# A change to a kernel

A Trainium2 kernel in raw Bass. Each change is traced through the code before it is run; then its result is given, and at the end why.

## The inputs

From the reference program:

~~~python
D_MODEL = 1024
BATCH = 1
SEQ = 512
DEPTH = 1
D_MIX = D_MODEL
ATTN_WIDTH = D_MIX // 2
SSM_WIDTH = D_MIX - ATTN_WIDTH
QK_NOPE_DIM = 128
QK_ROPE_DIM = 64
V_HEAD_DIM = 128
N_ATTN_HEADS = ATTN_WIDTH // V_HEAD_DIM
Q_RANK = D_MODEL // 4
KV_RANK = D_MODEL // 8
ROPE_THETA = 10000.0
Q_BLOCK = 128
SSM_GROUP_CH = 16
SSM_GROUPS = SSM_WIDTH // SSM_GROUP_CH
SSM_STATE = 64
DT_MIN = 1e-3
DT_MAX = 1e-1
EPS = 1e-6
SPLITS = (Q_RANK, KV_RANK, QK_ROPE_DIM, ATTN_WIDTH, SSM_WIDTH, SSM_WIDTH)
D_IN = sum(SPLITS)
DEPTH_2 = 2
HEAD_DIM = 64
N_NSA_HEADS = 8
N_NSA_KV = 2
NSA_GROUP = N_NSA_HEADS // N_NSA_KV
N_FOX_HEADS = 8
MIX_WIDTH = (N_NSA_HEADS + N_FOX_HEADS) * HEAD_DIM
N_BRANCH = 3
CMP_LEN = 32
CMP_STRIDE = 16
CMP_HIDDEN = 256
SEL_BLOCK = 64
SEL_TOPK = 16
WINDOW = 512
SEL_Q_BLOCK = 32
ROPE_THETA_2 = 500000.0
ROPE_DIMS = HEAD_DIM // 4
D_FF = 4 * D_MODEL
NORM_EPS = 1e-6
NEG_INF = -1e30
FORCED_SCORE = 1e4
NSA_Q_COLS = N_NSA_HEADS * HEAD_DIM
def setup_inputs(seed=0):
    out = dict(first_inputs(seed))
    for name, value in second_inputs(seed + 1).items():
        if name != "x":
            out[name + "_2"] = value
    return out
def setup_inputs(seed=0):
    import zlib
    import numpy as np
    out = dict(_drawn_inputs(seed))
    spreads = {}
    factors = {'s5_lam_re': 200.0,
     'b_glu': 8.0,
     'b_nsa_gate_2': 36.326,
     'cmp_pos_k_2': 8.0,
     'cmp_b1_k_2': 64.0,
     'cmp_b2_k_2': 200.0,
     'cmp_b1_v_2': 8.0,
     'cmp_b2_v_2': 6.528,
     's5_lam_im': 24.896,
     's5_log_dt': 26.168,
     's5_b_re': 34.376,
     's5_b_im': 34.432,
     's5_c_re': 34.008,
     's5_c_im': 34.472}
    for name, (base, spread) in spreads.items():
        noise = np.random.default_rng([zlib.crc32(name.encode()), seed]).standard_normal(out[name].shape)
        drawn = base * np.exp(spread * noise) if base else spread * noise
        out[name] = __import__('jax').numpy.asarray(drawn.astype(out[name].dtype))
    for name, factor in factors.items():
        out[name] = (out[name] * factor).astype(out[name].dtype)
    return out
~~~

## The kernel

This version passes the check below. Parts that the changes do not touch are left out, as marked.

~~~python
from contextlib import ExitStack
from collections import namedtuple
import numpy as np
import concourse.bass as bass
from concourse import mybir
F32 = mybir.dt.float32
F32R = mybir.dt.float32r
I32 = mybir.dt.int32
ALU = mybir.AluOpType
ACT = mybir.ActivationFunctionType
AX_X = mybir.AxisListType.X
P = 128
# ... lines 13 to 20 left out
G, CH, ST = 32, 16, 64
L = 8
NC = SEQ // L
NQ, GQ = 4, 8
SCALE1 = float(NOPE + ROPE1) ** -0.5
DEPTH = 2
HD = 64
# ... lines 28 to 45 left out
ROWS = 128
# ... lines 47 to 62 left out
def constants():
# ... lines 64 to 71 left out
    c2, s2 = rope_table_2()
    inv1 = np.float32(10000.0) ** (-np.arange(0, ROPE1, 2, dtype=np.float32) / np.float32(ROPE1))
    col = np.zeros((P, 8), np.float32)
    col[:, 0] = np.tile(inv1, 4)
    col[:, 1] = np.tile(np.repeat([-1.0, 1.0], 32), 2)
# ... lines 77 to 105 left out
DG = 2 * G
DQ = 2 * GQ
NK = L + 1
# ... lines 109 to 125 left out
def build(nc, a, out, first=True, second=True):
# ... lines 127 to 139 left out
    with ExitStack() as ctx:
        sem = namedtuple("Semaphores", names)(*[ctx.enter_context(nc.semaphore("s_" + n)) for n in names])
# ... lines 142 to 145 left out
        ps = [ctx.enter_context(nc.psum_tensor(f"ps{b}", [P, 512], F32)) for b in range(8)]
# ... lines 147 to 151 left out
        ident, swap2 = sb("ident", P), sb("swap2", P)
        tri, cos2, sin2 = sb("tri", SEQ), sb("cos2", SEQ), sb("sin2", SEQ)
        cmask, valid = sb("cmask", T, 32), sb("valid", T)
        rows, cols = sb("rows", P), sb("cols", ROWS)
# ... lines 156 to 168 left out
        BIGW = 28672
        at_BIG = nc.sbuf_base
        BIG = sb("BIG", BIGW)
# ... lines 172 to 212 left out
        R_NORM, R_B1, R_POS, R_B2K, R_BF = 19, 51, 59, 123, 125
# ... lines 214 to 326 left out
        def split_lo(eng, l, j):
            u, hi, lo, whole = parts_of(l, j)
            eng.wait_ge(sem.w_hi, NSPLIT * l + j + 1)
            if j == J_MLP or J_OUT <= j < J_MLP or l and j == 0:
                eng.wait_ge(sem.w_lo, NSPLIT * l + j)
            (nc.gpsimd if J_OUT <= j < J_MLP else nc.vector).tensor_tensor(lo, whole, hi.bitcast(F32), ALU.subtract).then_inc(sem.w_lo, 1)
# ... lines 333 to 340 left out
        def norm_squares(act, v, x_count):
            for t in range(T):
# ... lines 343 to 347 left out
                nc.scalar.activation(junk if v + V0 else BIG[:, 6144:6144 + D], X[:, t, :], ACT.Square, accum_out=ss[:, t:t + 1]).then_inc(sem.sq, 1)
        def norm_rstd(pool, v):
            for t in range(T):
# ... lines 351 to 353 left out
                pool_link(nc.gpsimd.tensor_scalar(ms[:, t:t + 1], ss[:, t:t + 1], 1.0 / D, EPS, ALU.mult, ALU.add))
# ... lines 355 to 360 left out
        def norm_transpose(pe, v, t):
            pe.wait_ge(sem.xn, T * v + t + 1)
            for half in range(2):
# ... lines 364 to 368 left out
                for k in range(4):
                    last = nc.tensor.transpose(ps[i % 4][:, P * k:P * k + P],
                                               xn[:, t % 2, 512 * half + P * k:512 * half + P * k + P], ident[:])
                last.then_inc(sem.xT, 1)
        def norm_evacuate(dve, v, t, chunked, low):
            g0 = R_PRE1 if chunked else R_NORM + 8 * (v + V0 - 1)
            for half in range(2):
                i = 2 * t + half
                dve.wait_ge(sem.xT, 8 * v + i + 1)
                gain = cols[:, g0 + 4 * half:g0 + 4 * half + 4]
                if chunked:
                    for k in range(4):
                        src = ps[i % 4][:, P * k:P * k + P].rearrange("p (c i) -> p i c", i=L)
                        dst = HT[:, 4 * half + k, :].rearrange("p (i c) -> p i c", i=L)[:, :, t * (P // L):(t + 1) * (P // L)]
                        last = nc.vector.tensor_scalar(dst, src, gain[:, k:k + 1], None, ALU.mult)
                else:
                    last = nc.vector.tensor_tensor(
                        low[0][:, 4 * half:4 * half + 4, P * t:P * t + P],
                        ps[i % 4][:].rearrange("p (k n) -> p k n", k=4),
                        gain[:, :, None].to_broadcast([P, 4, P]), ALU.mult)
# ... lines 389 to 396 left out
        def norm_lo(pool, v, low):
            for i in range(8):
                hi, lo, whole = norm_parts(low, i)
                pool.wait_ge(sem.x_hi, 8 * (v + V0 - 1) + i + 1)
                nc.gpsimd.tensor_tensor(lo, whole, hi.bitcast(F32), ALU.subtract).then_inc(sem.hT, 1)
# ... lines 402 to 420 left out
        def post_factor(pool, w, tile_half):
            last_e = {tile_half(e)[0]: e for e in range(8)}
            for t in range(T):
# ... lines 424 to 426 left out
                pool_link(nc.gpsimd.tensor_tensor(pms[:, t:t + 1], pss[:, t, 0:1], pss[:, t, 1:2], ALU.add))
                pool_link(nc.gpsimd.tensor_scalar(pms[:, t:t + 1], pms[:, t:t + 1], 1.0 / D, EPS, ALU.mult, ALU.add))
                nc.gpsimd.tensor_tensor(prstd[:, t:t + 1], pms[:, t:t + 1], neghalf[:, 0:1], ALU.pow)\
                    .then_inc(sem.post_rstd, 1)
        def post_add(dve, w, tile_half, first_bank=0, before=None):
            dve.wait_ge(sem.postgain_in, 16 * (w + 1))
            last_e = {tile_half(e)[0]: e for e in range(8)}
            def add(t):
                dve.wait_ge(sem.post_rstd, T * w + t + 1)
                dve.wait_ge(sem.post_y, 8 * w + last_e[t] + 1)
                nc.vector.scalar_tensor_tensor(X[:, t, :], Y[:, t, :], prstd[:, t:t + 1], X[:, t, :],
                                               ALU.mult, ALU.add).then_inc(sem.x_new, 1)
            waiting = []
            for e in range(8):
# ... lines 441 to 448 left out
                if len(waiting) > 1 or waiting and before:
                    add(waiting.pop(0))
            for t in waiting:
                add(t)
# ... lines 453 to 464 left out
        def dve_link(ins, eng=nc.vector):
            chains["dve"] += 1
            ins.then_inc(sem.dve_chain, 1)
            eng.wait_ge(sem.dve_chain, chains["dve"])
        def pool_link(ins, eng=nc.gpsimd):
            chains["pool"] += 1
            ins.then_inc(sem.pool_chain, 1)
            eng.wait_ge(sem.pool_chain, chains["pool"])
        def act_link(ins, eng=nc.scalar):
            chains["act"] += 1
            ins.then_inc(sem.act_chain, 1)
            eng.wait_ge(sem.act_chain, chains["act"])
        if first:
# ... lines 478 to 483 left out
            M3 = carve(13312, DQ, NK * CH)
            U8 = BIG[0:NC, 11264:11264 + G * P].rearrange("p (g n) -> p g n", g=G)
            M1 = carve(15616, DQ, L * CH)
            KT = BIG[0:CH, 11264:11264 + GQ * 240].rearrange("p (g n) -> p g n", g=GQ)
            TMP = BIG[:, 17664:17664 + 1152]
            TT = carve(18816, GQ, P)
            CC, SS_ = carve(19840, DQ, NC), carve(20864, DQ, NC)
            SA, SV = carve(21888, DQ, NC), carve(22912, DQ, NC)
            B1_, B2_ = carve(23936, DQ, CH), carve(24192, DQ, CH)
            BB, BW = carve(24448, DQ, CH), carve(24704, DQ, CH)
            C1_, C2_ = carve(24960, 2, P), carve(25216, 2, P)
            CN = carve(25472, 4, P)
# ... lines 496 to 501 stand in the diff
            LDT = BIG[:, 28176:28240]
            CRE, CIM = BIG[:, 28240:28304], BIG[:, 28304:28368]
            DT_ = BIG[0:CH, 28368:28400]
            DK = BIG[0:CH, 28400:28528].rearrange("p (g n) -> p g n", g=GQ)
            DECAY = BIG[:, 28528:28592]
            zss, zms, zrs = BIG[:, 28592:28594], BIG[:, 28594:28596], BIG[:, 28596:28604].rearrange("p (t n) -> p t n", n=2)
            QN, KN = carve(8192, H1, SEQ), carve(10240, H1, SEQ)
            QR, V1 = carve(12288, 2, SEQ), carve(13312, T, WIDE)
            COS1, SIN1 = BIG[:, 15360:15872], BIG[:, 15872:16384]
# ... lines 511 to 513 left out
            GTMP, BGLU = carve(24576, 2, WIDE), BIG[:, 25600:26112]
            ANG, ROT = carve(26112, 2, SEQ), carve(27136, 2, SEQ)
            POS = BIG[:, 24576:25088].bitcast(I32)
            JUNK1 = BIG[:, 28160:28672]
            KRT = ZT[:, 3, :]
            JUNK_Z = BIG[:, 6144:6144 + 256]
            col = sb("col", 8)
            rows1 = sb("rows1", P, parts=R_NORM)
            swap1, turn = sb("swap1", P), sb("turn", P)
            ass, ams, ars = sb("ass", 2, T), sb("ams", T), sb("ars", 2, T)
        def one_params_dma(act):
# ... lines 525 to 528 left out
            act.dma_start(LDT, a["s5_log_dt"].rearrange("a d g -> a (d g)").to_broadcast([P, DG])).then_inc(sem.par_in, 16)
            for dst, n in ((col, "c_col"), (swap1, "c_swap1"), (turn, "c_turn")):
                act.dma_start(dst[:], a[n]).then_inc(sem.par_in, 16)
            act.dma_start(DROW, a["s5_d"][0].rearrange("(g h) -> g h", h=CH)).then_inc(sem.par_in, 16)
        def one_bc_dma(act, q):
            if q:
                act.wait_ge(sem.b_bar, q)
                act.wait_ge(sem.cT_ps, q)
            gs_ = slice(GQ * q, GQ * q + GQ)
# ... lines 538 to 547 left out
        def one_pe(pe):
# ... lines 549 to 551 left out
            for i in range(2):
                nc.tensor.transpose(ps[6][:, DG * i:DG * i + DG], LAM[:, i, :], ident[0:DG, 0:DG])
            nc.tensor.transpose(ps[6][0:CH, P:P + G], DROW, ident[0:G, 0:G]).then_inc(sem.par_ps, 1)
# ... lines 555 to 559 left out
                                            start=(k == 0), stop=(k == KD - 1))
                last.then_inc(done, 1)
            for m in range(T):
                natural("u", m, m, 512, sem.u_ps)
            for m in range(T):
# ... lines 565 to 572 stand in the diff
                last.then_inc(sem.uT_ps, 1)
            for m in range(T):
                pe.wait_ge(sem.gs, m + 1)
                natural("za", m, m, 448, sem.za_ps)
            for m in range(T):
# ... lines 578 to 580 left out
                for k in range(4):
                    last = nc.tensor.transpose(ps[4 + m][:, P * k:P * k + P], ZN[:, m % 2, P * k:P * k + P], ident[:])
                last.then_inc(sem.znT_ps, 1)
            pe.wait_ge(sem.ga, T)
            pe.wait_ge(sem.znT, T)
            s5_pe_front(pe, 0)
            for q in range(NQ):
# ... lines 588 to 607 stand in the diff
            for b in range(4):
                for j in range(4):
                    last = nc.tensor.transpose(ps[b][:, P * j:P * j + P], M1[:, 4 * b + j, :], ident[:])
                last.then_inc(sem.m1T_ps, 1)
        def s5_pe_states(pe, q):
# ... lines 613 to 619 left out
            def by_minus_i(r):
                for d in range(2):
                    if r == 0:
                        pe.wait_ge(sem.st_sb, 2 * q + d + 1)
                    else:
                        pe.wait_ge(sem.state, 3 * q + d + 1)
                        pe.wait_ge(sem.turned, 4 * q + d + 1)
# ... lines 627 to 633 stand in the diff
                pe.wait_ge(sem.yp, 2 * q)
                pe.wait_ge(sem.y_sb, q)
            for b in range(2):
                for j in range(4):
                    g = 4 * b + j
                    lo = ps[4 + b][0:CH, P * j:P * j + P]
                    nc.tensor.matmul(lo, BB[:, GQ + g, :], M3[:, GQ + g, CH:NK * CH], start=True, stop=True)
                    nc.tensor.matmul(lo[:, P - CH:P], BB[:, g, :], M3[:, g, 0:CH], start=False, stop=True,
                                     skip_group_check=True)
                    last = nc.tensor.matmul(ps[6 + b][0:CH, 112 * j:112 * j + 112], BB[:, g, :], M3[:, g, CH:L * CH],
# ... lines 644 to 646 left out
        def s5_pe_outputs(pe, q):
            pe.wait_ge(sem.toep, 128 * (q + 1))
            pe.wait_ge(sem.state, 3 * q + 3)
            for g in range(GQ):
                y = ps[6][:, NC * g:NC * g + NC]
                nc.tensor.matmul(y, TT[:, g, :], UT[:, GQ * q + g, :], start=True, stop=True)
                nc.tensor.matmul(y[:, 1:NC], M3[:, g, CH:NK * CH], SV[:, g, 0:NC - 1], start=False, stop=True,
                                 skip_group_check=True)
                last = nc.tensor.matmul(y[:, 0:NC - 1], M3[:, GQ + g, 0:L * CH], SV[:, GQ + g, 0:NC - 1][:, ::-1],
                                        start=False, stop=True, skip_group_check=True)
            last.then_inc(sem.y_ps, 1)
        def s5_pe_turn(pe, q):
            pe.wait_ge(sem.y_sb, q + 1)
            for b in range(2):
                for j in range(4):
                    g = 4 * b + j
                    last = nc.tensor.transpose(ps[4 + b][0:NC, P * j:P * j + P], YS[:, NC * g:NC * g + NC], ident[:])
                last.then_inc(sem.yT_ps, 1)
        def glu_pe(pe):
            pe.wait_ge(sem.ge, 1)
            pe.wait_ge(sem.yp, 2 * NQ)
            pe.wait_ge(sem.y_sb, NQ)
            pe.wait_ge(sem.turned, 4 * NQ)
            for m in range(T):
                for k in range(4):
                    last = nc.tensor.transpose(ps[m][:, P * k:P * k + P], YG[:, m, P * k:P * k + P], ident[:])
# ... lines 673 to 712 left out
        def attention_pe(pe):
# ... lines 714 to 718 left out
            for u in range(NU1 + 4):
                if u < NU1:
# ... lines 721 to 723 left out
                    tok = slice(P * m, P * m + P)
# ... lines 725 to 729 left out
                if 0 <= w < NU1:
# ... lines 731 to 733 left out
                    for b in range(T):
                        last = nc.tensor.transpose(ps[3 + w % 2][:, P * b:P * b + P], PR1[:, w % 2, P * b:P * b + P], ident[:])
# ... lines 736 to 746 left out
        def mix_pe(pe):
            for i in range(8):
# ... lines 749 to 757 left out
                for k in range(4):
                    last = nc.tensor.transpose(ps[i][:, P * k:P * k + P], src[:, P * k:P * k + P], ident[:])
# ... lines 760 to 762 left out
        TT2 = nc.vector.tensor_tensor
        TS = nc.vector.tensor_scalar
        def reduce_angle(x, t1, t2):
            dve_link(TS(t1, x, 1.0 / TWO_PI, ROUND, ALU.mult, ALU.add))
            dve_link(TS(t1, t1, ROUND, None, ALU.subtract))
            for part in (PI2_A, PI2_B, PI2_C):
                dve_link(nc.vector.scalar_tensor_tensor(x, t1, -part, x, ALU.mult, ALU.add))
            dve_link(TS(t1, x, PI_SAFE, -PI_SAFE, ALU.min, ALU.max))
            dve_link(TS(t2, t1, -1.0, None, ALU.mult))
            dve_link(TT2(t2, t2, t1, ALU.max))
            return TS(t2, t2, -1.0, float(np.float32(np.pi / 2)), ALU.mult, ALU.add)
        def cmul(out_c, out_s, ac, as_, bc, bs, t1, t2):
            TT2(t1, as_, bs, ALU.mult)
            TT2(t2, as_, bc, ALU.mult)
            TT2(out_c, ac, bc, ALU.mult)
            dve_link(TT2(out_s, ac, bs, ALU.mult))
            TT2(out_c, out_c, t1, ALU.subtract)
            dve_link(TT2(out_s, out_s, t2, ALU.add))
        def one_params(dve):
# ... lines 782 to 784 left out
            TS(LR, ps[6][:, 0:DG], -1e-4, None, ALU.min)
# ... lines 786 to 792 left out
            dve.wait_ge(sem.amp, NK)
            dve_link(TT2(T1, CS_, EA[:, 1, :], ALU.mult))
            TT2(T2, SN, EA[:, 1, :], ALU.mult)
            dve_link(TS(T1, T1, 1.0, None, ALU.subtract))
# ... lines 797 to 800 left out
            dve_link(TT2(CRE, CRE, T2, ALU.add))
            dve_link(TT2(CIM, CIM, T1, ALU.subtract))
            dve_link(TT2(T1, LR, LR, ALU.mult))
            dve_link(TT2(DEN, LI, LI, ALU.mult))
            dve_link(TT2(DEN, DEN, T1, ALU.add))
# ... lines 806 to 808 left out
            dve_link(TS(CIM, CIM, col[:, 2:3], None, ALU.mult))
# ... lines 810 to 814 left out
            while n < L:
                b = lambda v: v[:, n:n + 1, :].to_broadcast([P, n, DG])
                t1, t2 = TMP[:, 0:n * DG].rearrange("p (n g) -> p n g", g=DG), TMP[:, 512:512 + n * DG].rearrange("p (n g) -> p n g", g=DG)
                cmul(UC[:, n + 1:2 * n + 1, :], US[:, n + 1:2 * n + 1, :], UC[:, 1:n + 1, :], US[:, 1:n + 1, :], b(UC), b(US), t1, t2)
                n *= 2
            TT2(AR, UC, EA, ALU.mult)
            dve_link(TT2(AI, US, EA, ALU.mult))
            nc.vector.tensor_copy(DECAY, EA[:, L, :])
            nc.vector.tensor_copy(WP[:, 0, 0, :], UC[:, L, :])
            dve_link(nc.vector.tensor_copy(WP[:, 1, 0, :], US[:, L, :]))
            for n in range(5):
                c, s = WP[:, 0, n, :], WP[:, 1, n, :]
                cmul(WP[:, 0, n + 1, :], WP[:, 1, n + 1, :], c, s, c, s, TMP[:, 0:DG], TMP[:, DG:2 * DG])
            nc.vector.tensor_copy(T1, T1).then_inc(sem.par, 1)
            dve.wait_ge(sem.par, 1)
        def by_group(v, q, d):
            return v[:, :, G * d + GQ * q:G * d + GQ * q + GQ].rearrange("p k g -> p g k")
        def s5_prepare(dve, q):
            def pg(v, width):
                w = v.rearrange("p (d g) -> p d g", d=2)[:, :, GQ * q:GQ * q + GQ]
                return w[:, :, :, None].to_broadcast([P, 2, GQ, width])
            four = lambda v: v.rearrange("p (d g) n -> p d g n", d=2)
# ... lines 837 to 840 left out
            for s in range(6):
                n = 2 ** s
                t = TMP[:, 0:DQ * n].rearrange("p (d g n) -> p d g n", d=2, n=n)
                t2 = four(SA)[:, :, :, 0:n]
                wc, ws = pg(WP[:, 0, s, :], n), pg(WP[:, 1, s, :], n)
                cmul(four(CC)[:, :, :, n:2 * n], four(SS_)[:, :, :, n:2 * n], four(CC)[:, :, :, 0:n], four(SS_)[:, :, :, 0:n],
                     wc, ws, t, t2)
# ... lines 848 to 850 left out
            t = TMP[:, 0:DQ * CH].rearrange("p (d g n) -> p d g n", d=2, n=CH)
            t2 = TMP[:, 512:512 + DQ * CH].rearrange("p (d g n) -> p d g n", d=2, n=CH)
            TT2(four(BB), pg(CRE, CH), four(B1_), ALU.mult)
            TT2(t, pg(CIM, CH), four(B2_), ALU.mult)
# ... lines 855 to 881 stand in the diff
            TS(C2_.rearrange("p a n -> p (a n)"), ps[7][:, 256:512], -1.0, None, ALU.mult).then_inc(sem.cT, 1)
            dve.wait_ge(sem.cT, q + 1)
# ... lines 884 to 906 stand in the diff
                dve.wait_ge(sem.st_sb, 2 * q + d + 1)
                TT2(flat(SV, d), flat(CC, d), flat(SA, d), ALU.mult)
                dve.wait_ge(sem.turn_ps, 4 * q + d + 1)
                dve_link(TT2(ps[2 + d][:], ps[2 + d][:], flat(SS_, d), ALU.mult))
                TT2(flat(SV, d), flat(SV, d), ps[2 + d][:], ALU.add).then_inc(sem.turned, 1)
                dve.wait_ge(sem.turned, 4 * q + d + 1)
            turn_back(0)
            for b in range(2):
                dve.wait_ge(sem.tap_ps, 2 * q + b + 1)
                r = slice(4 * b, 4 * b + 4)
                nc.vector.tensor_copy(KT[:, r, 0:P], ps[4 + b][0:CH, :].rearrange("p (g n) -> p g n", g=4))
                dve_link(nc.vector.tensor_copy(KT[:, r, P:P + 112], ps[6 + b][0:CH, 0:448].rearrange("p (g n) -> p g n", g=4)))
            dve_link(TT2(DK, ident[0:CH, None, 0:CH].to_broadcast([CH, GQ, CH]),
                         DT_[:, GQ * q:GQ * q + GQ, None].to_broadcast([CH, GQ, CH]), ALU.mult))
            TT2(KT[:, :, P - CH:P], KT[:, :, P - CH:P], DK, ALU.add).then_inc(sem.taps, 1)
            for d in range(2):
                if d:
                    turn_back(1)
                for g in range(GQ):
                    dg = G * d + GQ * q + g
                    last = nc.vector.tensor_tensor_scan(SA[:, GQ * d + g, :], DECAY[:, dg:dg + 1].to_broadcast([P, NC]),
                                                        SV[:, GQ * d + g, :], 0.0, ALU.mult, ALU.add)
                last.then_inc(sem.state, 1)
            for d in range(2):
                dve.wait_ge(sem.state, 3 * q + d + 1)
                dve.wait_ge(sem.turn_ps, 4 * q + d + 3)
                TT2(flat(SV, d), flat(CC, d), flat(SA, d), ALU.mult)
                dve_link(TT2(ps[2 + d][:], ps[2 + d][:], flat(SS_, d), ALU.mult))
                TT2(flat(SV, d), flat(SV, d), ps[2 + d][:], ALU.subtract).then_inc(sem.turned, 1)
                dve.wait_ge(sem.turned, 4 * q + d + 3)
            nc.vector.tensor_copy(DK[:, 0, 0:1], DK[:, 0, 0:1]).then_inc(sem.state, 1)
        def s5_outputs(dve, q):
            for b in range(2):
                dve.wait_ge(sem.yT_ps, 2 * q + b + 1)
                src = ps[4 + b][0:NC, :].rearrange("p (g m i n) -> p i m g n", g=4, m=T, i=2)
                for i in range(2):
                    c = CH * (GQ * q + 4 * b)
                    dst = YP[NC * i:NC * i + NC, :, c:c + 4 * CH].rearrange("p m (g n) -> p m g n", g=4)
                    last = nc.vector.tensor_copy(dst, src[:, i, :, :, :])
                last.then_inc(sem.yp, 1)
        def one_dve(dve):
            norm_dve(dve, 0, chunked=True)
# ... lines 949 to 957 stand in the diff
                    dve.wait_ge(sem.znT_ps, m - 1)
                z = ZN[:, m % 2, :]
                TS(z[:, 0:256], ps[m][:, 0:256], zrs[:, m, 0:1], None, ALU.mult)
                TS(z[:, 256:384], ps[m][:, 256:384], zrs[:, m, 1:2], None, ALU.mult)
                nc.vector.tensor_copy(z[:, 384:448], ps[m][:, 384:448])
                nc.vector.tensor_copy(z[:, 448:512], ps[m][:, 384:448]).then_inc(sem.zn, 1)
# ... lines 964 to 971 stand in the diff
                    s5_prepare(dve, q + 1)
                    s5_turn_c(dve, q + 1)
                    s5_taps_basis(dve, q + 1)
            s5_outputs(dve, NQ - 1)
# ... lines 976 to 980 left out
            dve_link(nc.vector.tensor_copy(ANG[:, 1, :].rearrange("p (i c) -> p i c", i=L), POS.rearrange("p (c i) -> p i c", i=L)))
            dve_link(TS(ang, ANG[:, 1, :], col[:, 0:1], None, ALU.mult))
            reduce_angle(ang, ROT[:, 0, :], ROT[:, 1, :]).then_inc(sem.angle, 1)
            dve.wait_ge(sem.trig, 2)
            TS(SIN1, SIN1, col[:, 1:2], None, ALU.mult).then_inc(sem.angle, 1)
            dve.wait_ge(sem.angle, 2)
            for m in range(T):
# ... lines 988 to 990 left out
                TT2(GTMP[:, m % 2, :], ps[4 + m][:], BGLU, ALU.add).then_inc(sem.glu_x, 1)
# ... lines 992 to 994 left out
            for r in range(3):
# ... lines 996 to 1000 left out
                TT2(raw, ROT[:, r % 2, :], ps[b][:], ALU.add).then_inc(sem.rope_done, 1)
# ... lines 1002 to 1005 left out
            for u in range(NU1 + 4):
# ... lines 1007 to 1018 left out
                if z >= 0 and z % 4 == 3:
# ... lines 1020 to 1024 left out
                    for m in range(T):
                        last = TS(O1[:, m, P * h:P * h + P], ps[5 + h % 2][:, P * m:P * m + P], r[:, m:m + 1], None, ALU.mult)
# ... lines 1027 to 1036 left out
        def mix1_copy(dve, i, m, row, k0):
            dve.wait_ge(sem.m1ix_ps, i + 1)
            dst = HT[:, k0:k0 + 4, :].rearrange("p k (c i) -> p k i c", i=L)[:, :, 2 * m:2 * m + 2, :]
            for k in range(4):
                last = TS(dst[:, k, :, :], ps[i][:, P * k:P * k + P].rearrange("p (i c) -> p i c", i=2),
                          cols[:, row + k:row + k + 1], None, ALU.mult)
            last.then_inc(sem.m1ix, 1)
        def znT_copy(dve, m):
            dve.wait_ge(sem.znT_ps, m + 1)
            src = ps[4 + m][:].rearrange("p (k n) -> p k n", k=4)
            TT2(ZT[:, 0:3, P * m:P * m + P], src[:, 0:3, :], cols[:, R_QN:R_QN + 3, None].to_broadcast([P, 3, P]), ALU.mult)
# ... lines 1048 to 1051 left out
        def one_act(act, post_gain, load_small):
# ... lines 1053 to 1058 left out
            for k in range(NK):
# ... lines 1060 to 1086 left out
            def turn_outputs(q):
                act.wait_ge(sem.y_ps, q + 1)
                nc.scalar.activation(YS, ps[6][:], ACT.Copy).then_inc(sem.y_sb, 1)
            for q in range(NQ):
                for b in range(4):
                    act.wait_ge(sem.m1T_ps, 4 * q + b + 1)
                    if b == 0:
                        act.wait_ge(sem.uT_ps, 4)
# ... lines 1095 to 1106 left out
                if q:
                    act.wait_ge(sem.y_ps, q)
                for i in range(L):
                    c = CH * (L - 1 - i)
                    act.dma_start(TT[CH * i:CH * i + CH, :, :], KT[:, :, c:c + P]).then_inc(sem.toep, 16)
            turn_outputs(NQ - 1)
            act.wait_ge(sem.yp, 2 * NQ)
            nc.scalar.activation(YG, YP, ACT.Gelu_apprx_tanh).then_inc(sem.ge, 1)
            act.wait_ge(sem.state, 3 * NQ)
            act.dma_start(POS, a["positions"].to_broadcast([P, SEQ])).then_inc(sem.pos_in, 16)
            act.dma_start(BGLU, a["b_glu"].to_broadcast([P, WIDE])).then_inc(sem.pos_in, 16)
# ... lines 1118 to 1145 left out
                                     accum_out=rs[:, u:u + 1]).then_inc(sem.a_exp, 1)
            for m in range(T):
                act.wait_ge(sem.a_o, H1)
                act.wait_ge(sem.mixer_sq, T + m)
                nc.scalar.activation(JUNK1, O1[:, m, :], ACT.Square, accum_out=ass[:, 1, m:m + 1]).then_inc(sem.mixer_sq, 1)
# ... lines 1151 to 1161 stand in the diff
                    pool_link(nc.gpsimd.tensor_scalar(ams[:, m:m + 1], ass[:, o, m:m + 1], 1.0 / WIDE, EPS, ALU.mult, ALU.add))
                    nc.gpsimd.tensor_tensor(ars[:, o, m:m + 1], ams[:, m:m + 1], neghalf[:, 0:1], ALU.pow).then_inc(sem.mixer_rstd, 1)
            post_factor(pool, 0, MIX)
        HEADS = [("sel", h) for h in range(NH)] + [("win", h) for h in range(NH)] + [("fox", h) for h in range(NH)]
        def q_of(kind, h, t):
            tok = slice(P * t, P * t + P)
# ... lines 1168 to 1184 left out
        def two_pe(pe, l):
# ... lines 1186 to 1192 left out
            def wide_product(bank, j, low, tok=slice(0, SEQ)):
# ... lines 1194 to 1239 left out
            def forget_transpose():
# ... lines 1241 to 1243 left out
                for t in range(T):
                    last = nc.tensor.transpose(ps[7][0:8, P * t:P * t + P], gf[:, t, NGATE:NGATE + 8], ident[:])
# ... lines 1246 to 1256 left out
            def cmp_transpose(t):
# ... lines 1258 to 1260 left out
                for g in range(KVG):
                    last = nc.tensor.transpose(ps[5][:, P * g:P * g + P], CP[:, g, :], ident[:])
# ... lines 1263 to 1311 left out
            for u in range(NU + LAG + 1):
# ... lines 1313 to 1330 left out
                if 0 <= w < NU:
# ... lines 1332 to 1336 left out
                    for b in range(w % 4 + 1):
                        last = nc.tensor.transpose(ps[3 + w % 2][:, P * b:P * b + P], PR[:, w % 4, P * b:P * b + P], ident[:])
# ... lines 1339 to 1416 left out
        def pt_wait(eng, l, u):
            if on_act(u):
                eng.wait_ge(sem.pT_act, N_ACT * l + ACT_BEFORE[u] + 1)
            else:
                eng.wait_ge(sem.pT_dve, (NU - N_ACT) * l + u - ACT_BEFORE[u] + 1)
# ... lines 1422 to 1552 left out
        def two_dve(dve, l):
# ... lines 1554 to 1558 left out
            def rotate(m):
# ... lines 1560 to 1562 left out
                if m < 2:
                    dst = (ksT, kwT)[m]
                    for g in range(KVG):
                        for o in range(2):
                            a_, b_ = slice(HD * g, HD * g + HD), slice(HD * o, HD * o + HD)
# ... lines 1568 to 1588 left out
            def cmp_softmax(t):
# ... lines 1590 to 1603 left out
                nc.vector.tensor_tensor(pv, pv, csum[:, :, None].to_broadcast([P, NH, 32]), ALU.mult).then_inc(sem.cs_p, 1)
# ... lines 1605 to 1613 left out
            nc.vector.tensor_tensor(gx[:], gf[:, :, 0:NGATE], gbias[:, l, None, :].to_broadcast([P, T, NGATE]), ALU.add)\
# ... lines 1615 to 1618 left out
            nc.vector.tensor_scalar(ffz[:], ps[7][0:8, :], cols[0:8, R_BF + l:R_BF + l + 1], None, ALU.add)\
                .then_inc(sem.ff_z, 1)
            dve.wait_ge(sem.gate_e, l + 1)
            dve_link(nc.vector.tensor_scalar(gx[:], gx[:], 1.0, None, ALU.add))
            nc.vector.reciprocal(gate[:], gx[:]).then_inc(sem.gate, 1)
            dve.wait_ge(sem.ff_part, 3 * l + 3)
            dve_link(nc.vector.scalar_tensor_tensor(ffz[:], ffz[:], 0.0, ffm[:], ALU.min, ALU.subtract))
            nc.vector.tensor_tensor_scan(ffc[:], ones[0:8, 0:1].to_broadcast([8, SEQ]), ffz[:], 0.0, ALU.mult, ALU.add).then_inc(sem.ff_cum, 1)
# ... lines 1627 to 1649 left out
            for u in range(NU + LAG + 2):
                if u < NU:
# ... lines 1652 to 1656 left out
                    nc.vector.tensor_tensor_reduce(s_bank(u)[:, 0:w], s_bank(u)[:, 0:w], tri[:, SEQ - w:SEQ], 1.0,
                                                   3.0e38, ALU.add, ALU.min, mn[:, t:t + 1]).then_inc(sem.s_masked, 1)
# ... lines 1659 to 1666 left out
                if z >= 0 and z % 4 == 3:
# ... lines 1668 to 1676 left out
                    for t in range(T):
# ... lines 1678 to 1681 left out
                        else:
                            base = CO[:, t, HD * h:HD * h + HD] if kind == "sel" else dst
                            last = nc.vector.scalar_tensor_tensor(dst, src, r[:, t:t + 1], base, ALU.mult, ALU.add)
# ... lines 1685 to 1700 left out
        def add_outputs(dve, l, g, half, tiles):
            if g:
                dve.wait_ge(sem.mlp_sum, mlp_count(l, g - 1, half))
            for t in tiles:
# ... lines 1705 to 1708 left out
                else:
                    last = nc.vector.tensor_tensor(bank if g == NG - 1 else y, bank, y, ALU.add)
                last.then_inc(sem.mlp_sum, 1)
        def two_pool(pool, l):
# ... lines 1713 to 1716 left out
            for i in range(2):
                pool.wait_ge(sem.proj_sb, NPJ * l + 5 + i)
                r0 = R_POS + 32 * i + LP * l
                for g in range(KVG):
                    src = window(X2[i], g)
                    last = nc.gpsimd.tensor_tensor(E[i][:, :, NCMP * g:NCMP * g + NCMP], src,
                                                   cols[:, r0:r0 + LP, None].to_broadcast([P, LP, NCMP]), ALU.add)
# ... lines 1724 to 1737 left out
            for i in range(8):
                hi, lo, whole = norm_parts(HL_MIX, i)
                pool.wait_ge(sem.mixT_hi, 8 * l + i + 1)
                nc.gpsimd.tensor_tensor(lo, whole, hi.bitcast(F32), ALU.subtract).then_inc(sem.mixT_lo, 1)
# ... lines 1742 to 1744 left out
            for f in range(NF):
                pool.wait_ge(sem.relu, NF * l + f + 1)
                r, i = relu[:, f % 2, :], f % FG
                pool_link(nc.gpsimd.tensor_tensor(r, r, r, ALU.mult))
                if f >= FG:
                    pool.wait_ge(sem.down, down_count(l, f // FG - 1, 1, i // 2))
                pool_link(nc.gpsimd.tensor_copy(uT_hi[:, i, :], r))
                nc.gpsimd.tensor_tensor(uT_lo[:, i, :], r, uT_hi[:, i, :].bitcast(F32), ALU.subtract).then_inc(sem.relu_sq, 1)
# ... lines 1753 to 1757 left out
        V0 = 0 if first else 1
# ... lines 1759 to 1765 left out
        if first:
            vectors1 += [(R_PRE1, a["pre_norm_g"][0]), (R_QN, a["q_norm_g"][0]), (R_KVN, a["kv_norm_g"][0]),
                        (R_AO, a["attn_out_g"][0]), (R_SO, a["ssm_out_g"][0])]
        for l in range(DEPTH):
            vectors2 += [(R_NORM + 16 * l, a["g_pre_mix_2"][l]), (R_NORM + 16 * l + 8, a["g_pre_mlp_2"][l]),
# ... lines 1771 to 1775 left out
        for l in range(DEPTH):
            small += [(gbias[:, l, :], a["b_nsa_gate_2"][l:l + 1, :].to_broadcast([P, NGATE])),
                      (b2v[:, l, :], a["cmp_b2_v_2"][l:l + 1, :].to_broadcast([P, HD])),
                      (w2k[:, l, :, 0:HD], a["cmp_w2_k_2"][l].rearrange("(j p) d -> p j d", p=P)),
                      (w2k[:, l, :, HD:P], a["cmp_w2_k_2"][l].rearrange("(j p) d -> p j d", p=P)),
                      (w2v[:, l, :, :], a["cmp_w2_v_2"][l].rearrange("(j p) d -> p j d", p=P))]
        N_ROWS1, N_SMALL = 16 * len(vectors1), 16 * len(small)
# ... lines 1783 to 1794 stand in the diff
        def _(sp):
            for t in range(T):
                sp.dma_start(X[:, t, :], a["x"][P * t:P * t + P, :]).then_inc(x_in[t], 16)
            if first:
                sp.wait_ge(sem.rows_in, N_ROWS1)
                sp.wait_ge(sem.par_in, N_PAR)
            for u in units:
# ... lines 1802 to 1817 left out
                if u.name == "uq":
                    for q in range(1, NQ):
# ... lines 1820 to 1822 left out
        def _(pool):
            nc.gpsimd.memset(neghalf[:], -0.5).then_inc(sem.const_set, 1)
            nc.gpsimd.memset(rows[:], 0.0).then_inc(sem.const_set, 1)
# ... lines 1826 to 1830 left out
            if first:
                one_pool(pool)
            if second:
                pool.wait_ge(sem.cols_ready, B1 + 1)
# ... lines 1835 to 1838 left out
        def _(act):
            act.dma_start(ident[:], a["c_ident"]).then_inc(sem.consts_in, 16)
# ... lines 1841 to 1844 left out
            def load_small():
                if first:
                    act.wait_ge(sem.rows_in, N_ROWS1)
                act.wait_ge(sem.const_set, 6)
                load_rows(rows, vectors2)
                for o in range(2):
                    act.dma_start(rows[R_B2K:R_B2K + DEPTH, HD * o:HD * o + HD], a["cmp_b2_k_2"][0:DEPTH, :]).then_inc(sem.rows_in, 16)
                act.dma_start(rows[R_BF:R_BF + DEPTH, 0:8], a["b_forget_2"][0:DEPTH, :]).then_inc(sem.rows_in, 16)
                for dst, src in small:
                    act.dma_start(dst, src).then_inc(sem.small_in, 16)
            def post_gain(w, src):
                if w:
                    act.wait_ge(sem.post_y, 8 * w)
                act.dma_start(postg[:], src.to_broadcast([P, D])).then_inc(sem.postgain_in, 16)
            if first:
# ... lines 1860 to 1863 left out
            if second:
                act.wait_ge(sem.cols_ready, B1 + 1)
# ... lines 1866 to 1873 left out
        def _(pe):
            pe.wait_ge(sem.consts_in, 16)
            pe.wait_ge(sem.const_set, 6)
            if first:
                pe.wait_ge(sem.rows_in, N_ROWS1)
                nc.tensor.transpose(ps[7][:, 0:R_NORM], rows1[:], ident[0:R_NORM, 0:R_NORM]).then_inc(sem.cols_ps, 1)
            else:
                turn_rows(pe)
            if first:
# ... lines 1883 to 1888 left out
        def _(dve):
            dve.wait_ge(sem.const_set, 6)
            if first:
                dve.wait_ge(sem.cols_ps, 1)
                nc.vector.tensor_copy(cols[:, 0:R_NORM], ps[7][:, 0:R_NORM]).then_inc(sem.cols_ready, 1)
                dve.wait_ge(sem.cols_ready, 1)
            else:
                copy_cols(dve)
            if first:
# ... lines 1898 to 1925 left out
~~~

## The check

Each version is built for the chip and then run in the instruction-level simulator with its race detector on. The run must end, and the outputs must be finite and agree with the reference within bounds. A version can fail by a data race, a semaphore race, a deadlock, NaN or inf, wrong values, a read of memory that it has not written, or a refusal by the build. The simulator fills memory that was never written with NaN and refuses most reads of bytes that still belong to an earlier tile. The race detector takes semaphore waits and drains, with what follows from them, as order. Queue order serves between TensorE's matmuls and transposes, except in the row-tile case below; on another engine it does not order a compute instruction's write after an earlier compute instruction's read, whatever the distance. It also counts as data races, when nothing orders them, two engines on one PSUM bank and 32-partition quadrant, reads included; two matmuls from different row tiles of one tiling mode into one bank and quadrant; and two Pool instructions in which different Q7 cores both read or both write the same 16 partitions, the cores being counted from each operand's start partition. A wait on an engine's compute instruction covers its earlier compute instructions. Most reads of SBUF or PSUM bytes last written under another tensor's name are refused, padding included.

## Change 1, to the kernel above

~~~diff
--- before.py
+++ after.py
@@ -496,6 +496,7 @@
             AR, AI = carve(25984, NK, DG), carve(26560, NK, DG)
             WP = BIG[:, 27136:27136 + 2 * 6 * DG].rearrange("p (a n g) -> p a n g", a=2, n=6)
             YS = BIG[:, 8192:8192 + 512]
+            TMP_P = BIG[:, 8704:8704 + 512]
             LAM = BIG[0:DG, 27904:28160].rearrange("p (a n) -> p a n", a=2)
             DROW = BIG[0:G, 28160:28176]
             PA = BIG[:, 19840:22144].rearrange("p (n g) -> p n g", g=DG)
@@ -565,8 +566,11 @@
                 pe.wait_ge(sem.u_sb, m + 1)
                 natural("gs", m, m, 512, sem.gs_ps)
             turn_rows(pe)
+            pe.wait_ge(sem.cols_ready, 1)
+            s5_pe_c(pe, 0)
             pe.wait_ge(sem.par, 1)
             pe.wait_ge(sem.cols_ready, 2)
+            pe.wait_ge(sem.cT, 1)
             for b in range(4):
                 for g in range(8):
                     last = nc.tensor.transpose(ps[4 + b][:, NC * g:NC * g + NC], U8[:, 8 * b + g, :], ident[0:NC, 0:NC])
@@ -588,20 +592,22 @@
                 s5_pe_states(pe, q)
                 s5_pe_outputs(pe, q)
                 if q + 1 < NQ:
+                    s5_pe_c(pe, q + 1)
                     s5_pe_front(pe, q + 1)
                 s5_pe_turn(pe, q)
             glu_pe(pe)
             latent_pe(pe)
             attention_pe(pe)
             mix_pe(pe)
-        def s5_pe_front(pe, q):
+        def s5_pe_c(pe, q):
             pe.wait_ge(sem.bc_in, N_BC * (q + 1))
             if q:
                 pe.wait_ge(sem.taps, q)
             for j in range(4):
                 last = nc.tensor.transpose(ps[7][:, P * j:P * j + P], CN[:, j, :], ident[:])
             last.then_inc(sem.cT_ps, 1)
-            pe.wait_ge(sem.m1, q + 1)
+        def s5_pe_front(pe, q):
+            pe.wait_ge(sem.m1, 2 * q + 2)
             if q:
                 pe.wait_ge(sem.st_sb, 2 * q)
                 pe.wait_ge(sem.turned, 4 * q)
@@ -627,7 +633,7 @@
                     nc.tensor.matmul(ps[2 + d][:], turn[:], SA[:, GQ * d:GQ * d + GQ, :].rearrange("p g c -> p (g c)"),
                                      start=True, stop=True).then_inc(sem.turn_ps, 1)
             by_minus_i(0)
-            pe.wait_ge(sem.m3, q + 1)
+            pe.wait_ge(sem.m3, 2 * q + 2)
             pe.wait_ge(sem.cT, q + 1)
             pe.wait_ge(sem.b_bar, q + 1)
             if q:
@@ -855,27 +861,29 @@
             TT2(four(BW), pg(CRE, CH), four(B2_), ALU.mult)
             dve_link(TT2(t2, pg(CIM, CH), four(B1_), ALU.mult))
             TT2(four(BB), four(BB), t, ALU.add)
-            TT2(four(BW), four(BW), t2, ALU.subtract).then_inc(sem.b_bar, 1)
+            dve_link(TT2(four(BW), four(BW), t2, ALU.subtract))
+            TS(BW.rearrange("p g n -> p (g n)"), BW.rearrange("p g n -> p (g n)"), col[:, 2:3], None, ALU.mult)\
+                .then_inc(sem.b_bar, 1)
             dve.wait_ge(sem.b_bar, q + 1)
             if q:
                 dve.wait_ge(sem.m1T_ps, 4 * q)
-            for d in range(2):
-                step = slice(L - 1, None, -1) if d == 0 else slice(0, L)
-                m = M1[:, GQ * d:GQ * d + GQ, :].rearrange("p g (k n) -> p g k n", n=CH)
-                t = TMP[:, 0:GQ * P].rearrange("p (g k n) -> p g k n", g=GQ, n=CH)
-                ar = by_group(AR, q, d)[:, :, step][:, :, :, None].to_broadcast([P, GQ, L, CH])
-                ai = by_group(AI, q, d)[:, :, step][:, :, :, None].to_broadcast([P, GQ, L, CH])
-                bb = BB[:, GQ * d:GQ * d + GQ, None, :].to_broadcast([P, GQ, L, CH])
-                bw = BW[:, GQ * d:GQ * d + GQ, None, :].to_broadcast([P, GQ, L, CH])
-                TT2(m, ar, bb, ALU.mult)
-                dve_link(TT2(t, ai, bw, ALU.mult))
-                last = nc.vector.scalar_tensor_tensor(
-                    M1[:, GQ * d:GQ * d + GQ, :].rearrange("p g n -> p (g n)"), TMP[:, 0:GQ * P], col[:, 2:3],
-                    M1[:, GQ * d:GQ * d + GQ, :].rearrange("p g n -> p (g n)"), ALU.mult, ALU.add)
-                if d == 0:
-                    dve_link(last)
-            last.then_inc(sem.m1, 1)
-            dve.wait_ge(sem.m1, q + 1)
+            s5_inputs(nc.vector, dve_link, q, 0, TMP[:, 0:GQ * P], GQ).then_inc(sem.m1, 1)
+            dve.wait_ge(sem.m1, 2 * q + 2)
+        def s5_inputs(eng, link, q, d, temp, n):
+            step = slice(L - 1, None, -1) if d == 0 else slice(0, L)
+            for g in range(0, GQ, n):
+                b_ = slice(GQ * d + g, GQ * d + g + n)
+                m = M1[:, b_, :].rearrange("p g (k n) -> p g k n", n=CH)
+                t = temp.rearrange("p (g k n) -> p g k n", g=n, n=CH)
+                ar, ai = (by_group(v, q, d)[:, g:g + n, step][:, :, :, None].to_broadcast([P, n, L, CH]) for v in (AR, AI))
+                bb, bw = (v[:, b_, None, :].to_broadcast([P, n, L, CH]) for v in (BB, BW))
+                eng.tensor_tensor(m, ar, bb, ALU.mult)
+                link(eng.tensor_tensor(t, ai, bw, ALU.mult))
+                last = eng.tensor_tensor(M1[:, b_, :].rearrange("p g n -> p (g n)"), M1[:, b_, :].rearrange("p g n -> p (g n)"),
+                                         temp, ALU.add)
+                if g + n < GQ:
+                    link(last)
+            return last
         def s5_turn_c(dve, q):
             dve.wait_ge(sem.cT_ps, q + 1)
             TS(C1_.rearrange("p a n -> p (a n)"), ps[7][:, 0:256], col[:, 2:3], -1.0, ALU.mult, ALU.mult)
@@ -884,23 +892,37 @@
         def s5_taps_basis(dve, q):
             if q:
                 dve.wait_ge(sem.y_ps, q)
-            for d in range(2):
-                if q and d:
-                    s5_outputs(dve, q - 1)
-                step = slice(0, NK) if d == 0 else slice(NK - 1, None, -1)
-                m = M3[:, GQ * d:GQ * d + GQ, :].rearrange("p g (k n) -> p g k n", n=CH)
-                t = TMP[:, 0:GQ * NK * CH].rearrange("p (g k n) -> p g k n", g=GQ, n=CH)
-                ar = by_group(AR, q, d)[:, :, step][:, :, :, None].to_broadcast([P, GQ, NK, CH])
-                ai = by_group(AI, q, d)[:, :, step][:, :, :, None].to_broadcast([P, GQ, NK, CH])
-                c1 = C1_[:, d, :].rearrange("p (g n) -> p g n", g=GQ)[:, :, None, :].to_broadcast([P, GQ, NK, CH])
-                c2 = C2_[:, d, :].rearrange("p (g n) -> p g n", g=GQ)[:, :, None, :].to_broadcast([P, GQ, NK, CH])
-                TT2(m, ar, c1, ALU.mult)
-                dve_link(TT2(t, ai, c2, ALU.mult))
-                last = TT2(m, m, t, ALU.add)
-                if d == 0:
-                    dve_link(last)
-            last.then_inc(sem.m3, 1)
-            dve.wait_ge(sem.m3, q + 1)
+            s5_powers(nc.vector, dve_link, q, 0, TMP[:, 0:GQ * NK * CH], GQ).then_inc(sem.m3, 1)
+            if q:
+                s5_outputs(dve, q - 1)
+            dve.wait_ge(sem.m3, 2 * q + 2)
+        def s5_powers(eng, link, q, d, temp, n):
+            step = slice(0, NK) if d == 0 else slice(NK - 1, None, -1)
+            for g in range(0, GQ, n):
+                b_ = slice(GQ * d + g, GQ * d + g + n)
+                m = M3[:, b_, :].rearrange("p g (k n) -> p g k n", n=CH)
+                t = temp.rearrange("p (g k n) -> p g k n", g=n, n=CH)
+                ar, ai = (by_group(v, q, d)[:, g:g + n, step][:, :, :, None].to_broadcast([P, n, NK, CH]) for v in (AR, AI))
+                c1, c2 = (v[:, d, :].rearrange("p (g n) -> p g n", g=GQ)[:, g:g + n, None, :].to_broadcast([P, n, NK, CH])
+                          for v in (C1_, C2_))
+                eng.tensor_tensor(m, ar, c1, ALU.mult)
+                link(eng.tensor_tensor(t, ai, c2, ALU.mult))
+                last = eng.tensor_tensor(M3[:, b_, :].rearrange("p g n -> p (g n)"), M3[:, b_, :].rearrange("p g n -> p (g n)"),
+                                         temp, ALU.add)
+                if g + n < GQ:
+                    link(last)
+            return last
+        def s5_pool_inputs(pool, q):
+            pool.wait_ge(sem.b_bar, q + 1)
+            if q:
+                pool.wait_ge(sem.m1T_ps, 4 * q)
+            s5_inputs(nc.gpsimd, pool_link, q, 1, TMP_P, GQ // 2).then_inc(sem.m1, 1)
+        def s5_pool_powers(pool, q):
+            pool.wait_ge(sem.cT, q + 1)
+            if q:
+                pool.wait_ge(sem.y_ps, q)
+            s5_powers(nc.gpsimd, pool_link, q, 1, SV.rearrange("p g c -> p (g c)")[:, 0:GQ // 2 * NK * CH], GQ // 2)\
+                .then_inc(sem.m3, 1)
         def s5_main(dve, q):
             flat = lambda v, d: v[:, GQ * d:GQ * d + GQ, :].rearrange("p g c -> p (g c)")
             def turn_back(d):
@@ -949,9 +971,11 @@
             one_params(dve)
             s5_prepare(dve, 0)
             copy_cols(dve)
+            s5_turn_c(dve, 0)
             for b in range(4):
                 dve.wait_ge(sem.uT_ps, b + 1)
                 nc.vector.tensor_copy(UT[:, 8 * b:8 * b + 8, :], ps[4 + b][:].rearrange("p (g c) -> p g c", g=8)).then_inc(sem.uT, 1)
+            s5_taps_basis(dve, 0)
             for m in range(T):
                 dve.wait_ge(sem.za_rstd, m + 1)
                 if m >= 2:
@@ -964,8 +988,6 @@
                 if m >= 1:
                     znT_copy(dve, m - 1)
             znT_copy(dve, T - 1)
-            s5_turn_c(dve, 0)
-            s5_taps_basis(dve, 0)
             for q in range(NQ):
                 s5_main(dve, q)
                 if q + 1 < NQ:
@@ -1151,11 +1173,16 @@
             post_squares(act, 0, MIX, mixed(0))
         def one_pool(pool):
             norm_rstd(pool, 0)
+            s5_pool_inputs(pool, 0)
+            s5_pool_powers(pool, 0)
             for m in range(T):
                 pool.wait_ge(sem.za_sq, m + 1)
                 pool_link(nc.gpsimd.tensor_scalar(zms[:, 0:1], zss[:, 0:1], 1.0 / Q_RANK, EPS, ALU.mult, ALU.add))
                 pool_link(nc.gpsimd.tensor_scalar(zms[:, 1:2], zss[:, 1:2], 1.0 / KV_RANK, EPS, ALU.mult, ALU.add))
                 nc.gpsimd.tensor_tensor(zrs[:, m, :], zms, neghalf[:, 0:2], ALU.pow).then_inc(sem.za_rstd, 1)
+            for q in range(1, NQ):
+                s5_pool_inputs(pool, q)
+                s5_pool_powers(pool, q)
             for o in range(2):
                 for m in range(T):
                     pool.wait_ge(sem.mixer_sq, T * o + m + 1)
@@ -1783,12 +1810,10 @@
         N_ROWS = N_ROWS1 + 16 * (len(vectors2) + 3)
         def turn_rows(pe):
             pe.wait_ge(sem.rows_in, N_ROWS)
-            if first:
-                pe.wait_ge(sem.cols_ready, 1)
-            nc.tensor.transpose(ps[7][:, 0:ROWS], rows[:], ident[:]).then_inc(sem.cols_ps, 1)
+            nc.tensor.transpose(ps[4][:, 0:ROWS], rows[:], ident[:]).then_inc(sem.cols_ps, 1)
         def copy_cols(dve):
             dve.wait_ge(sem.cols_ps, B1 + 1)
-            nc.vector.tensor_copy(cols[:, R_NORM:ROWS], ps[7][:, R_NORM:ROWS]).then_inc(sem.cols_ready, 1)
+            nc.vector.tensor_copy(cols[:, R_NORM:ROWS], ps[4][:, R_NORM:ROWS]).then_inc(sem.cols_ready, 1)
             dve.wait_ge(sem.cols_ready, B1 + 1)
         block = ctx.enter_context(nc.Block())
         @block.sync
~~~

### Trace

1. Hunks in order.
 - 496: adds `TMP_P`, BIG columns 8704:9216, after `YS` (8192:8704).
 - 565: PE runs `s5_pe_c(pe, 0)` (four CN transposes into ps[7]) after `turn_rows`, then waits `cT` 1 before the U8 transposes into ps[4..7].
 - 588: `s5_pe_front` is split. `s5_pe_c` is called separately, and the m1 wait becomes 2q+2.
 - 627: the m3 wait becomes 2q+2.
 - 855: BW is multiplied by `col[:, 2:3]` before b_bar. M1 is built by `s5_inputs`, d=0 on DVE and d=1 elsewhere.
 - 884: M3 is built by `s5_powers`, d=0 on DVE. New Pool functions `s5_pool_inputs` and `s5_pool_powers` build d=1, with temporaries in TMP_P and SV.
 - 949/964: DVE runs `s5_turn_c(0)` before the uT copies and `s5_taps_basis(0)` after them, ahead of the za work.
 - 1151: Pool calls the new functions for q=0 before the za statistics, and for q=1..3 after them.
 - 1783: `turn_rows`/`copy_cols` move from ps[7] to ps[4], and the cols_ready 1 wait leaves `turn_rows`.

2. Sizes of the temporaries. TMP_P has 512 columns; `s5_inputs` with n = 4 needs 4·128 = 512. The SV temporary is 4·9·16 = 576 of SV's 16·64 = 1024 columns. DVE uses 8·128 = 1024 and 8·144 = 1152 of TMP's 1152. All fit. Whether other tenants sit at 8704 during q=0 rests on lines left out.

3. Can the m1 wait be met by the wrong increments? For q=0 DVE adds one and Pool adds one, and 2 needs both. For q=1 DVE reaches its increment only after `dve.wait_ge(sem.m1, 2)`, and Pool's needs b_bar 2, which DVE issues after that same wait. So 4 needs all four, and at q=3 8 needs all eight. The m3 count works alike: Pool's q+1 increment needs cT q+2, and DVE issues that after m3 reached 2q+2. Neither count is ambiguous.

4. Arithmetic. Old: m = ar·bb + sign·(ai·bw). New: BW is pre-multiplied by the sign, so m + ai·bw is the same value. `dve_link` stands between the subtract and the scaling of BW. M3's formula is unchanged. Values agree.

5. PSUM bank of `turn_rows`. `turn_rows` writes ps[4]; `copy_cols` reads it and raises cols_ready to 2; PE waits `cols_ready, 2` before the U8 transposes reach ps[4]. The banks used by `natural` for u and gs are left out; za uses ps[m], m = 0..3. In ps[7], `s5_pe_c(0)` waits cols_ready 1, which follows DVE's first copy out of ps[7]. The U8 transposes with b=3 write ps[7] only after `pe.wait_ge(sem.cT, 1)`, so C1_ and C2_ have been read out by then. These are ordered.

6. Does it deadlock at the start? DVE `s5_prepare(0)` raises b_bar 1; Pool then produces its m1 increment and DVE passes m1 ≥ 2. `copy_cols` needs cols_ps from PE, which waits on nothing later than gs work and rows. `s5_turn_c(0)` needs cT_ps 1, issued by PE before its `par` wait. DVE then raises cT, PE does U8, and DVE does the uT copies and M3 d=0. Pool's za statistics follow its powers, which need cT only. No cycle.

7. Middle trip, q=0 to q=1. PE: outputs(0), c(1) after taps 1, front(1) after m1 4, then turn(0). DVE: `s5_prepare(1)`, `s5_turn_c(1)`, then d=0 powers and `s5_outputs(0)`, which needs yT_ps from turn(0). Front(1) needs only m1 4, already raised in prepare(1). Pool's powers wait y_ps 1, so M3 and SV have been read by outputs(0). The last trip, q=3, has the same order. Closes.

8. What lies under M3 at q=0? `M3 = carve(13312, DQ, NK * CH)` covers 13312 + 16·144 = 13312:15616. `U8 = BIG[0:NC, 11264:11264 + G * P]` covers 11264 + 4096 = 11264:15360 on partitions 0..63. They overlap at 13312:15360. Is every first write to M3 after PE's last read of U8?

9. DVE half. M3 d=0 is columns 13312:14464, that is U8 groups 16..24. `s5_taps_basis(dve, 0)` stands after the loop `dve.wait_ge(sem.uT_ps, b + 1)` for b = 0..3, so uT_ps = 4 and all U8 transposes are complete. Ordered.

10. Pool half. d=1 is M3 groups 8..15: 13312 + 8·144 = 14464 to 15616. In U8, 14464 − 11264 = 3200 = 25·128, so groups 25..31 lie underneath, read by PE at b=3, `U8[:, 8 * b + g, :]`. The Pool writer is `eng.tensor_tensor(m, ar, c1, ALU.mult)` on nc.gpsimd, for g=0 on columns 14464:15040 and for g=4 on 15040:15616.
 Within `one_pool`, Pool's waits up to there for q=0 are the norm_rstd waits, b_bar 1, its own links, and `pool.wait_ge(sem.cT, q + 1)` = 1. The `if q:` y_ps wait is skipped. No wait on uT_ps or uT appears.

11. Does cT imply that U8 has been read? PE waits `pe.wait_ge(sem.cT, 1)` before the U8 transposes. So cT 1 comes before the reads, and releases Pool and PE together. PE increments uT_ps afterwards, and only DVE is shown waiting for it before M3. The Trainium skill's architecture page says that the engines run in parallel and synchronise only through semaphores. Pool's write to 14464:15360 on partitions 0..63 is therefore unordered with PE's reads of groups 25..31.
 Before the change all of M3's first writes were on DVE, behind its uT_ps waits; the move to Pool lost that order.

12. Other Pool places. M1 begins at 15616, past U8's end, so `s5_pool_inputs(0)` does not touch U8. For q ≥ 1 the m1T_ps 4q and y_ps q waits cover M1, M3 and SV. `tensor_tensor` on Pool has SBUF operands only, which is legal. Pool's g=0 and g=4 passes share a temporary, with `link(last)` between them.

13. Forecast. The race in steps 10 and 11 exists on every schedule, because no chain joins the two accesses. It is met at q=0, before any output. Corrupted U8 values, and so wrong numbers, would be a later consequence. The forecast is a data race between Pool's M3 write and PE's U8 read.

Verdict before the run: it fails with a data race (chance of passing: 4 in 100).

### Result

The version failed with a data race.

~~~text
RaceCondition: Single-core race (core 0)
READ(BIG) without proper synchronization with prior op WRITE(BIG) which is Pool instruction #26, but this READ is only synchronized with Pool instructions through #25.
Prior Instruction I-576 :  PL TensorTensor wait:S[s_cT]>=1 out=[dt.float32@BIG_set+14464:[[28672, 128], [1, 576]]] in=[dt.float32@BIG_set+26528:[[28672, 128], [1, 4], [-64, 9], [0, 16]], dt.float32@BIG_set+25088:[[28672, 128], [16, 4], [0, 9], [1, 16]]] op=AluOpType.mult 
Current Instruction I-4064 :  PE Matmult out=[dt.float32@ps7_set+64:[[512, 128], [1, 64]]] in=[dt.float32@ident_set:[[128, 64], [1, 64]], dt.float32@BIG_set+14464:[[28672, 64], [1, 128]]] start_tensor_calc=True stop_tensor_calc=True is_transpose=True tile_size=(64, 128) tile_position=(0, 0) 
~~~

## Trying a fix

Steps 10 and 11 found this fault. I-576 is Pool's q = 0 product into M3 at 14464, released by cT 1; I-4064 is PE's transpose of U8 group 25, at 11264 + 25·128 = 14464. Pool lacks a wait for uT_ps 4.

~~~diff
--- before.py
+++ after.py
@@ -922,4 +922,6 @@
             if q:
                 pool.wait_ge(sem.y_ps, q)
+            else:
+                pool.wait_ge(sem.uT_ps, 4)
             s5_powers(nc.gpsimd, pool_link, q, 1, SV.rearrange("p g c -> p (g c)")[:, 0:GQ // 2 * NK * CH], GQ // 2)\
                 .then_inc(sem.m3, 1)
~~~

PE's fourth uT_ps increment follows every U8 read, so both Pool passes over 14464:15616 are ordered after them. PE needs only cT 1 for those transposes, and Pool's m1 increment comes earlier, so no cycle forms. For q ≥ 1 the y_ps wait already serves. The remaining risk is an unprinted tenant of TMP_P or SV, or a later hidden race; the printed counts and waits show none. Chance of passing: 86 in 100.

The patched version passed the check.

The run confirms that the added wait orders Pool's first M3 writes after PE's U8 reads; the patched version was not run on a chip. It cures the fault. Groups 25 to 31 are all read at b=3, so a count of 4 is the least that serves. Pool's q=0 powers give up their overlap with the U8 transposes; d=1 stays on Pool. The sentence that PE needs only `cT` 1 is too narrow: before those transposes PE also waits for `par` 1 and `cols_ready` 2, but DVE raises both before `cT` 1, so there is still no cycle. No further printed place shows the slip.

## Why change 1 failed

The rule is the check's: only semaphore waits and drains, with what follows from them, order two engines. The Trainium skill's architecture page agrees: engines run in parallel and synchronise only through semaphores. A chip could be harmed as well, since PE could transpose M3 products in place of u (not run).

The trace in hindsight. Steps 10 and 11 decided it, and the message bears them out.

One step is false. Step 7 says "Front(1) needs only m1 4", but `s5_pe_front` also waits, under `if q:`, for `st_sb` 2 and `turned` 4. `s5_main(0)` waits for that `st_sb` value and raises `turned` to 4 before `s5_prepare(1)`, so no cycle follows. Its remark on q = 3 holds for the trip from q = 2 to q = 3; in the loop trip q = 3 itself, `if q + 1 < NQ:` skips `s5_pe_c` and `s5_pe_front`.

The patched version settles the doubts of steps 2 and 5 about left-out lines for the simulator only: it has the same `TMP_P` place and the same bank moves. The trace named no second fault, and the run of the patched version showed none.

To carry over. When part of a buffer's first write moves to another engine, list the waits the old engine had already passed, and check for every earlier tenant of those columns that waits or drains, directly or through a chain, order the new engine's write after the tenant's last use. A wait for an event that only releases that use does not order it.
